# Regrouping the PSUM accumulators over four partition quadrants, with a reworked final merge and store of a column-sum kernel

A Trainium2 kernel in Tile, reviewed for correctness before it was run.

## The reference

~~~python
import numpy as np
def setup_inputs():
    batch, seq, dim = 32, 1024, 2048
    return {
        "grad_output": np.random.randn(batch, seq, dim).astype(np.float32),
    }
def reference(grad_output: np.ndarray) -> np.ndarray:
    return np.sum(grad_output, axis=(0, 1)).astype(np.float32)
import numpy as _np_drawn
_drawn = setup_inputs
def setup_inputs():
    _np_drawn.random.seed(23049383)
    return _drawn()
~~~

## The kernel before

This version passed the check below.

~~~python
from contextlib import ExitStack
import concourse.bass as bass
import concourse.tile as tile
from concourse import mybir
from concourse._compat import with_exitstack
P = 128
ROWS = 8
RING = 3
FOLDS = (3, 3, 3)
PAIR = 2
SINGLE = (2, 1)
PLACES = (0, 3, 8, 11, 6, 13, 14)
N = 512
HALF = 256
@with_exitstack
def kernel_body(
    ctx: ExitStack,
    tc: tile.TileContext,
    grad_output: bass.AP,
    out: bass.AP,
):
    nc = tc.nc
    fp32 = mybir.dt.float32
    D = out.shape[-1]
    flat = grad_output.rearrange("b s d -> (b s) d")
    R = flat.shape[0]
    G = P // 4
    W = ROWS * D
    tail_rows = sum(FOLDS) + PAIR + sum(SINGLE) + 1
    n_bulk = R // P // ROWS - (1 + tail_rows) // ROWS
    c1, c2 = 2 * N, 2 * N + 2 * HALF
    assert R % (P * ROWS) == 0 and tail_rows == 2 * ROWS - 1 and n_bulk % RING == 0
    assert D == c2 + 2 * HALF
    add = mybir.AluOpType.add
    def sb(name, cols):
        return nc.alloc_sbuf_tensor(name, [P, cols], fp32).ap()
    def ps(name):
        return nc.alloc_psum_tensor(name, [P, N], fp32).ap()
    ring = sb("ring", RING * W)
    sumrow = sb("sumrow", D)
    ones = sb("ones", P)
    zero = sb("zero", N)
    warm = sb("warm", 8)
    res1 = ring[:, (n_bulk - 1) % RING * W :][:, :N]
    res = ring[:, (n_bulk - 1) % RING * W + N :][:, : D - c1]
    acc1, acc2, acc3 = ps("acc1"), ps("acc2"), ps("acc3")
    ends = (c1, c2, D)
    sem = nc.alloc_semaphore
    full = [sem(f"full{s}") for s in range(RING)]
    fold_in = [sem(f"fold_in{k}") for k in range(len(FOLDS))]
    pair_in, paired = sem("pair_in"), sem("paired")
    summed, moved = sem("summed"), sem("moved")
    single_in = [sem(f"single_in{k}") for k in range(len(SINGLE))]
    part_in = [sem(f"part_in{k}") for k in range(3)]
    part_done = [sem(f"part_done{k}") for k in range(3)]
    part_res = [sem(f"part_res{k}") for k in range(3)]
    cons, folded, free, taken = sem("cons"), sem("folded"), sem("free"), sem("taken")
    stored, warm_in, first_in = sem("stored"), sem("warm_in"), sem("first_in")
    def wait(engine, semaphore, value):
        engine.wait_ge(semaphore, value).then_inc(semaphore, -value)
    def slot(s, r0, r1):
        return ring[:, s * W + r0 * D : s * W + r1 * D]
    row = 0
    def load(dst, m, semaphore):
        nonlocal row
        src = flat[row : row + m * P]
        row += m * P
        if m > 1:
            src = src.rearrange("(p m) d -> p (m d)", p=P)
        return nc.sync.dma_start(out=dst, in_=src).then_inc(semaphore, 16)
    tc.no_tile_sem_insts.add(load(sumrow[:], 1, first_in).ins.name)
    for i in range(RING):
        tc.no_tile_sem_insts.add(load(slot(i, 0, ROWS), ROWS, full[i]).ins.name)
    tc.close()
    tc.compile()
    for i in range(RING, n_bulk):
        nc.sync.wait_ge(free, i - RING + 2)
        load(slot(i % RING, 0, ROWS), ROWS, full[i % RING])
    sizes = FOLDS + (PAIR,) + SINGLE
    tail = []
    for k, semaphore in enumerate(fold_in + [pair_in] + single_in):
        s, q = divmod(PLACES[k], ROWS)
        if q == 0:
            nc.sync.wait_ge(free, n_bulk - RING + 2 + s)
        s = (n_bulk + s) % RING
        assert q + sizes[k] <= ROWS
        load(slot(s, q, q + sizes[k]), sizes[k], semaphore)
        tail.append(slot(s, q, q + sizes[k]))
    s, q = divmod(PLACES[-1], ROWS)
    last = slot((n_bulk + s) % RING, q, q + 1)
    for semaphore, c0, c in zip(part_in, (0,) + ends, ends):
        nc.sync.dma_start(out=last[:, c0:c], in_=flat[row:, c0:c]).then_inc(semaphore, 16)
    wait(nc.sync, free, 1 + n_bulk)
    nc.vector.memset(ones[:], 1.0).then_inc(warm_in, 1)
    nc.vector.memset(zero[:], 0.0).then_inc(cons, 1)
    def fold(rows, m):
        while m > 2:
            h = m // 2
            nc.vector.tensor_tensor(
                out=rows[:, : h * D], in0=rows[:, : h * D],
                in1=rows[:, (m - h) * D : m * D], op=add,
            )
            nc.vector.drain()
            m -= h
        wait(nc.vector, taken, 1)
        nc.vector.tensor_tensor(
            out=sumrow[:], in0=rows[:, :D], in1=rows[:, D : 2 * D], op=add
        ).then_inc(folded, 1)
    wait(nc.vector, first_in, 16)
    nc.vector.sem_inc(folded, 1)
    with nc.vector.Fori(0, n_bulk // RING):
        for s in range(RING):
            wait(nc.vector, full[s], 16)
            fold(slot(s, 0, ROWS), ROWS)
    for k, rows in enumerate(tail[: len(FOLDS)]):
        wait(nc.vector, fold_in[k], 16)
        fold(rows, FOLDS[k])
    pair = tail[len(FOLDS)]
    wait(nc.vector, pair_in, 16)
    nc.vector.tensor_tensor(
        out=pair[:, :D], in0=pair[:, :D], in1=pair[:, D:], op=add
    ).then_inc(paired, 1)
    wait(nc.vector, taken, 1)
    wait(nc.vector, summed, 1)
    nc.vector.tensor_copy(
        out=acc3[: 2 * G, :HALF], in_=acc2[: 2 * G, HALF:]
    ).then_inc(moved, 1)
    wait(nc.tensor, cons, 1)
    for sums, m in (acc1, P), (acc2, 2 * G):
        nc.tensor.matmul(
            sums[:m, :], lhsT=ones[:, :m], rhs=zero[:, :], start=True, stop=False,
            skip_group_check=True,
        )
    def matmul(sums, g, rhs, stop=False):
        return nc.tensor.matmul(
            sums[g * G : (g + 1) * G, :], lhsT=ones[:, :G], rhs=rhs, start=False,
            stop=stop, tile_position=(0, g * G), skip_group_check=True,
        )
    def sum_row(row):
        for h in range(2):
            matmul(acc1, 2 + h, row[:, h * N : (h + 1) * N])
        halves = row[:, c1:].rearrange("p (k h x) -> p h k x", k=2, x=HALF)
        for h in range(2):
            ins = matmul(acc2, h, halves[:, h, :, :])
        return ins
    def filler():
        nc.tensor.matmul(
            acc3[:, :], lhsT=ones[:], rhs=zero[:], start=True, stop=False,
            skip_group_check=True,
        )
    with nc.tensor.Fori(0, 1 + n_bulk):
        wait(nc.tensor, folded, 1)
        nc.tensor.sem_inc(free, 1)
        sum_row(sumrow).then_inc(taken, 1)
    with nc.tensor.Fori(0, len(FOLDS)):
        for _ in range(3):
            filler()
        wait(nc.tensor, folded, 1)
        sum_row(sumrow).then_inc(taken, 1)
    wait(nc.tensor, single_in[0], 16)
    for q in range(SINGLE[0]):
        sum_row(tail[-2][:, q * D : (q + 1) * D])
    wait(nc.tensor, paired, 1)
    sum_row(pair[:, :D])
    wait(nc.tensor, single_in[1], 16)
    sum_row(tail[-1]).then_inc(summed, 1)
    wait(nc.tensor, part_in[0], 16)
    for h in range(2):
        ins = matmul(acc1, 2 + h, last[:, h * N : (h + 1) * N], stop=True)
    ins.then_inc(part_done[0], 1)
    wait(nc.tensor, moved, 1)
    for k, sums in (1, acc2[:, :HALF]), (2, acc3[:, :HALF]):
        wait(nc.tensor, part_in[k], 16)
        for h in range(2):
            c0 = ends[k - 1] + h * HALF
            ins = matmul(sums, h, last[:, c0 : c0 + HALF], stop=True)
        ins.then_inc(part_done[k], 2)
    wait(nc.scalar, warm_in, 1)
    nc.scalar.copy(out=warm[:], in_=ones[:, :8])
    wait(nc.scalar, part_done[0], 1)
    nc.scalar.copy(out=res1[2 * G :, :], in_=acc1[2 * G :, :]).then_inc(part_res[0], 1)
    for k in (1, 2):
        c0 = ends[k - 1] - c1
        sums = (acc2, acc3)[k - 1]
        wait(nc.vector, part_done[k], 1)
        nc.vector.tensor_copy(
            out=res[:1, c0 : c0 + HALF], in_=sums[:1, :HALF]
        ).then_inc(part_res[k], 1)
        wait(nc.scalar, part_done[k], 1)
        nc.scalar.copy(
            out=res[:1, c0 + HALF : c0 + 2 * HALF], in_=sums[G : G + 1, :HALF]
        ).then_inc(part_res[k], 1)
    wait(nc.sync, part_res[0], 1)
    nc.sync.dma_start(
        out=out[:c1].rearrange("(g x) -> g x", x=N), in_=res1[2 * G :: G, :]
    ).then_inc(stored, 16)
    for k in (1, 2):
        c0, c = ends[k - 1], 2 * HALF
        wait(nc.sync, part_res[k], 2)
        nc.sync.dma_start(
            out=out[c0 : c0 + c].rearrange("(g x) -> g x", g=1),
            in_=res[:1, c0 - c1 : c0 - c1 + c],
        ).then_inc(stored, 16)
    wait(nc.sync, stored, 48)
_INS = ['grad_output']
_OUTS = [((2048,), 'float32')]
def kernel(**inputs):
    import numpy as _np
    import concourse.bacc as _bacc
    import concourse.tile as _tile
    from concourse import mybir as _mybir
    from concourse.bass_utils import run_bass_kernel_spmd as _run
    nc = _bacc.Bacc("TRN2", target_bir_lowering=False, num_devices=1)
    arrays, args = {}, []
    for name in _INS:
        a = _np.ascontiguousarray(inputs[name])
        if a.dtype.kind in "iu":
            a = a.astype(_np.int64)
        arrays[f"in_{name}_dram"] = a
        args.append(nc.dram_tensor(f"in_{name}_dram", a.shape, _mybir.dt.from_np(a.dtype), kind="ExternalInput").ap())
    for i, (shape, dtype) in enumerate(_OUTS):
        dt = _mybir.dt.from_np(_np.dtype(dtype))
        args.append(nc.dram_tensor(f"out_{i}_dram", shape, dt, kind="ExternalOutput").ap())
    with _tile.TileContext(nc) as tc:
        kernel_body(tc, *args)
    r = _run(nc, [arrays], core_ids=[0])
    got = tuple(r.results[0][f"out_{i}_dram"] for i in range(len(_OUTS)))
    return got[0]
~~~

## The change

The kernel sums a (32, 1024, 2048) gradient over its first two axes. The change keeps the whole running sum in one PSUM bank, `acc`, as four column groups on the four 32-partition quadrants, each group holding 256 columns of the left half and 256 of the right half of D. When the main sum is done, ScalarE copies the right half to `acc2`, where TensorE adds the last row's right half, and the left half to SBUF, where VectorE adds the last row's left half from `acc1`. The results then leave in two stores instead of three.

~~~diff
--- before.py
+++ after.py
@@ -3,16 +3,15 @@
 import concourse.tile as tile
 from concourse import mybir
 from concourse._compat import with_exitstack
 P = 128
+X = 256
 ROWS = 8
 RING = 3
 FOLDS = (3, 3, 3)
 PAIR = 2
 SINGLE = (2, 1)
 PLACES = (0, 3, 8, 11, 6, 13, 14)
-N = 512
-HALF = 256
 @with_exitstack
 def kernel_body(
     ctx: ExitStack,
     tc: tile.TileContext,
@@ -27,11 +26,13 @@
     G = P // 4
     W = ROWS * D
     tail_rows = sum(FOLDS) + PAIR + sum(SINGLE) + 1
     n_bulk = R // P // ROWS - (1 + tail_rows) // ROWS
-    c1, c2 = 2 * N, 2 * N + 2 * HALF
+    N = 2 * X
+    c1 = 4 * X
+    ends = (c1, c1 + N, D)
     assert R % (P * ROWS) == 0 and tail_rows == 2 * ROWS - 1 and n_bulk % RING == 0
-    assert D == c2 + 2 * HALF
+    assert D == c1 + 2 * N
     add = mybir.AluOpType.add
     def sb(name, cols):
         return nc.alloc_sbuf_tensor(name, [P, cols], fp32).ap()
     def ps(name):
@@ -40,21 +41,21 @@
     sumrow = sb("sumrow", D)
     ones = sb("ones", P)
     zero = sb("zero", N)
     warm = sb("warm", 8)
-    res1 = ring[:, (n_bulk - 1) % RING * W :][:, :N]
-    res = ring[:, (n_bulk - 1) % RING * W + N :][:, : D - c1]
-    acc1, acc2, acc3 = ps("acc1"), ps("acc2"), ps("acc3")
-    ends = (c1, c2, D)
+    left = sb("left", X)
+    res1 = ring[:, (n_bulk - 1) % RING * W :][:, :X]
+    res = ring[:, (n_bulk - 1) % RING * W + X :][:, : D - c1]
+    acc, acc1, acc2 = ps("acc"), ps("acc1"), ps("acc2")
     sem = nc.alloc_semaphore
     full = [sem(f"full{s}") for s in range(RING)]
     fold_in = [sem(f"fold_in{k}") for k in range(len(FOLDS))]
     pair_in, paired = sem("pair_in"), sem("paired")
-    summed, moved = sem("summed"), sem("moved")
+    summed, moved, left_in = sem("summed"), sem("moved"), sem("left_in")
     single_in = [sem(f"single_in{k}") for k in range(len(SINGLE))]
     part_in = [sem(f"part_in{k}") for k in range(3)]
     part_done = [sem(f"part_done{k}") for k in range(3)]
-    part_res = [sem(f"part_res{k}") for k in range(3)]
+    left_res, right_res = sem("left_res"), sem("right_res")
     cons, folded, free, taken = sem("cons"), sem("folded"), sem("free"), sem("taken")
     stored, warm_in, first_in = sem("stored"), sem("warm_in"), sem("first_in")
     def wait(engine, semaphore, value):
         engine.wait_ge(semaphore, value).then_inc(semaphore, -value)
@@ -120,42 +121,33 @@
     nc.vector.tensor_tensor(
         out=pair[:, :D], in0=pair[:, :D], in1=pair[:, D:], op=add
     ).then_inc(paired, 1)
     wait(nc.vector, taken, 1)
-    wait(nc.vector, summed, 1)
-    nc.vector.tensor_copy(
-        out=acc3[: 2 * G, :HALF], in_=acc2[: 2 * G, HALF:]
-    ).then_inc(moved, 1)
     wait(nc.tensor, cons, 1)
-    for sums, m in (acc1, P), (acc2, 2 * G):
+    def clear(sums):
         nc.tensor.matmul(
-            sums[:m, :], lhsT=ones[:, :m], rhs=zero[:, :], start=True, stop=False,
+            sums[:, :], lhsT=ones[:], rhs=zero[:], start=True, stop=False,
             skip_group_check=True,
         )
-    def matmul(sums, g, rhs, stop=False):
+    def matmul(sums, g, rhs, start=False, stop=False):
         return nc.tensor.matmul(
-            sums[g * G : (g + 1) * G, :], lhsT=ones[:, :G], rhs=rhs, start=False,
+            sums[g * G : (g + 1) * G, :], lhsT=ones[:, :G], rhs=rhs, start=start,
             stop=stop, tile_position=(0, g * G), skip_group_check=True,
         )
+    def groups(row):
+        return row.rearrange("p (k g x) -> p g k x", k=2, x=X)
     def sum_row(row):
-        for h in range(2):
-            matmul(acc1, 2 + h, row[:, h * N : (h + 1) * N])
-        halves = row[:, c1:].rearrange("p (k h x) -> p h k x", k=2, x=HALF)
-        for h in range(2):
-            ins = matmul(acc2, h, halves[:, h, :, :])
+        for g in range(4):
+            ins = matmul(acc, g, groups(row)[:, g, :, :])
         return ins
-    def filler():
-        nc.tensor.matmul(
-            acc3[:, :], lhsT=ones[:], rhs=zero[:], start=True, stop=False,
-            skip_group_check=True,
-        )
+    clear(acc)
     with nc.tensor.Fori(0, 1 + n_bulk):
         wait(nc.tensor, folded, 1)
         nc.tensor.sem_inc(free, 1)
         sum_row(sumrow).then_inc(taken, 1)
     with nc.tensor.Fori(0, len(FOLDS)):
         for _ in range(3):
-            filler()
+            clear(acc2)
         wait(nc.tensor, folded, 1)
         sum_row(sumrow).then_inc(taken, 1)
     wait(nc.tensor, single_in[0], 16)
     for q in range(SINGLE[0]):
@@ -164,45 +156,45 @@
     sum_row(pair[:, :D])
     wait(nc.tensor, single_in[1], 16)
     sum_row(tail[-1]).then_inc(summed, 1)
     wait(nc.tensor, part_in[0], 16)
-    for h in range(2):
-        ins = matmul(acc1, 2 + h, last[:, h * N : (h + 1) * N], stop=True)
+    for g in range(4):
+        ins = matmul(acc1[:, :X], g, groups(last)[:, g, 0, :], True, True)
     ins.then_inc(part_done[0], 1)
     wait(nc.tensor, moved, 1)
-    for k, sums in (1, acc2[:, :HALF]), (2, acc3[:, :HALF]):
+    for k in (1, 2):
         wait(nc.tensor, part_in[k], 16)
-        for h in range(2):
-            c0 = ends[k - 1] + h * HALF
-            ins = matmul(sums, h, last[:, c0 : c0 + HALF], stop=True)
+        for g in (2 * k - 2, 2 * k - 1):
+            ins = matmul(acc2[:, :X], g, groups(last)[:, g, 1, :], stop=True)
         ins.then_inc(part_done[k], 2)
     wait(nc.scalar, warm_in, 1)
     nc.scalar.copy(out=warm[:], in_=ones[:, :8])
-    wait(nc.scalar, part_done[0], 1)
-    nc.scalar.copy(out=res1[2 * G :, :], in_=acc1[2 * G :, :]).then_inc(part_res[0], 1)
+    wait(nc.scalar, summed, 1)
+    nc.scalar.copy(out=acc2[:, :X], in_=acc[:, X:]).then_inc(moved, 1)
+    nc.scalar.copy(out=left[:], in_=acc[:, :X]).then_inc(left_in, 1)
+    wait(nc.vector, left_in, 1)
+    wait(nc.vector, part_done[0], 1)
+    nc.vector.tensor_tensor(
+        out=res1[:, :], in0=left[:], in1=acc1[:, :X], op=add
+    ).then_inc(left_res, 1)
     for k in (1, 2):
-        c0 = ends[k - 1] - c1
-        sums = (acc2, acc3)[k - 1]
-        wait(nc.vector, part_done[k], 1)
-        nc.vector.tensor_copy(
-            out=res[:1, c0 : c0 + HALF], in_=sums[:1, :HALF]
-        ).then_inc(part_res[k], 1)
-        wait(nc.scalar, part_done[k], 1)
-        nc.scalar.copy(
-            out=res[:1, c0 + HALF : c0 + 2 * HALF], in_=sums[G : G + 1, :HALF]
-        ).then_inc(part_res[k], 1)
-    wait(nc.sync, part_res[0], 1)
+        for g, engine, copy in (
+            (2 * k - 2, nc.vector, nc.vector.tensor_copy),
+            (2 * k - 1, nc.scalar, nc.scalar.copy),
+        ):
+            wait(engine, part_done[k], 1)
+            copy(
+                out=res[:1, g * X : (g + 1) * X], in_=acc2[g * G : g * G + 1, :X]
+            ).then_inc(right_res, 1)
+    wait(nc.sync, left_res, 1)
     nc.sync.dma_start(
-        out=out[:c1].rearrange("(g x) -> g x", x=N), in_=res1[2 * G :: G, :]
+        out=out[:c1].rearrange("(g x) -> g x", x=X), in_=res1[::G, :]
     ).then_inc(stored, 16)
-    for k in (1, 2):
-        c0, c = ends[k - 1], 2 * HALF
-        wait(nc.sync, part_res[k], 2)
-        nc.sync.dma_start(
-            out=out[c0 : c0 + c].rearrange("(g x) -> g x", g=1),
-            in_=res[:1, c0 - c1 : c0 - c1 + c],
-        ).then_inc(stored, 16)
-    wait(nc.sync, stored, 48)
+    wait(nc.sync, right_res, 4)
+    nc.sync.dma_start(
+        out=out[c1:].rearrange("(g x) -> g x", g=1), in_=res[:1, :]
+    ).then_inc(stored, 16)
+    wait(nc.sync, stored, 32)
 _INS = ['grad_output']
 _OUTS = [((2048,), 'float32')]
 def kernel(**inputs):
     import numpy as _np
~~~

## The check

The check is the build for the chip, then a run in the instruction-level simulator with its race detector on. The run must end, and the outputs must be finite and agree with the reference within bounds. The ways it can end:

A. it passes
B. a data race: two accesses to the same memory (SBUF, PSUM or DRAM) that nothing orders, a PSUM bank conflict among them
C. a semaphore race: a wait that different increments can meet, or an increment or clear that is not ordered with a wait and can change what the wait sees
D. deadlock or hang: instructions wait on each other for ever, whether the build finds the cycle, the simulator stops, or the run times out
E. NaN or inf turns up in an output or on the way
F. wrong values: finite, but they differ from the reference by more than the check allows
G. a read of memory that was never written or still holds another tile's data, or an access out of bounds
H. the build refuses the kernel: no space, an operand or instruction that the hardware rules do not allow, or a check of the builder such as low-precision accumulation
I. the chip stops the program with an error

## The review, before the run

**PSUM bank `acc2`, the place that deserves the least trust.**
- The writers are `clear(acc2)` (nine times), then `nc.scalar.copy(out=acc2[:, :X], in_=acc[:, X:])`, then the matmuls of `for k in (1, 2)`.
- The clears precede the matmul carrying `summed` in TensorE order, and ScalarE waits on `summed`. TensorE waits on `moved` before it adds. These writes are ordered.
- After `part_done[1]`, VectorE reads partition 0 (quadrant 0) and ScalarE reads partition 32 (quadrant 1).
- TensorE may meanwhile run the k=2 matmuls into partitions 64-127 of the same bank. Only `part_in[2]` gates them, so nothing orders them against those reads.
- The old code put the two parts in separate banks, so this TensorE/reader overlap is new.
- No bytes are shared and the quadrants differ. The Trainium skill's PSUM page states that collisions are per bank and 32-partition quadrant, and that different quadrants of one bank run clean.
- The old version already let VectorE and ScalarE read two quadrants of one bank together. A checker that works by whole bank would flag the new overlap; one that follows the hardware rule would not.

**Accumulating onto ScalarE data.** The k=1,2 matmuls use `start=False`. Their written bits were set on all 128 partitions and 512 columns by `clear(acc2)`, and ScalarE writes leave bits alone, so the matmul adds. The old code relied on the same mechanism with a VectorE copy into `acc3`.

**`acc`.** `clear(acc)` sets all bits and zeros. Every `sum_row` then adds four [32, 512] outputs. ScalarE reads it only after `summed`, and TensorE never writes it again. Reading it with no stop flag matches the old early read of `acc2`.

**`acc1`.** The four matmuls use `start=True, stop=True`, one per quadrant, so none clears another's bits. All 128 × 256 elements that VectorE reads are written, and `part_done[0]` sits on the last one. No other engine touches this bank at that time.

**Indices.** `groups` maps column k·1024 + g·256 + x.
- `acc[g*32, :256]` holds columns g·256 onwards; `acc[g*32, 256:]` holds 1024 + g·256 onwards.
- `groups(last)[:, g, 0, :]` lies in 0..1023, covered by `part_in[0]`.
- With k=1, g=0,1 gives 1024..1535; with k=2, g=2,3 gives 1536..2047. These match `ends`.
- `res1[::G, :]` takes rows 0, 32, 64, 96 into `out[:1024]`. `res[:1, :]` is 1024 wide and goes to `out[1024:]`.

**Semaphores.**
- `taken`: 31 + 3 = 34 increments; VectorE waits 33 times in `fold` and once after the pair.
- `free` reaches 31 = `1 + n_bulk`, unchanged.
- `summed`, `moved`, `left_in`, `left_res` and `part_done[0]`: one increment and one wait each.
- `part_done[1]` and `part_done[2]`: +2, one wait each on VectorE and ScalarE, as before.
- `right_res`: two from each engine, and the wait is for 4, so only all of them satisfy it.
- `stored`: two stores, wait 32.

**Deadlock.** ScalarE needs `summed` and gives `moved`, then `left_in`. TensorE gives `summed` and `part_done[0]` before it waits on `moved`. VectorE needs `left_in` and `part_done[0]`. There is no cycle.

**Result buffers.** `res1` and `res` lie in ring slot 2. The tail uses slots 0 and 1 only ((30 + s) % 3 for s = 0, 1). The last bulk fold in slot 2 precedes both writers through `folded`, then `summed` or `taken`. The two column ranges are disjoint.

**Space and operands.**
- SBUF: 196608 + 8192 + 512 + 2048 + 32 + 1024 = 208416 bytes per partition, under about 212992 usable.
- PSUM: three full banks.
- The new `tensor_tensor` has one PSUM input, and PSUM writes are fp32.
- Tile columns 0, 32, 64, 96 were all used before.

**Numerics.** The sums stay fp32 and regroup only one final addition. Every element read is initialised.

Chances: A 83%, B 9%, C 1%, D 1%, E 1%, F 2%, G 1%, H 2%, I 0%.
Forecast: A.

## The result

The version passed the check. It also gave the right result on a Trainium2 chip.

## An earlier try

An earlier version of this change failed with a data race:

~~~text
PsumBankConflict: PSUM bank conflict (core 0): Activation READ(acc) and the earlier PE WRITE(acc) both use PSUM bank 0, partitions 0-31, and nothing orders them: the earlier instruction is PE instruction #163 and engine Activation is only synchronized with PE instructions through #162. Two engines may not access one 2048-byte PSUM bank within the same 32-partition quadrant at the same time, reads included and whether or not their bytes overlap (here partitions 0-31 on PE and 0-127 on Activation): the bank is one single-ported RAM per partition and the hardware does not arbitrate. On trn2 the NEFF runs to completion and NRT reports TRAINIUM_NC_ERROR_TYPE_PSUM_COLLISION (NRT_EXEC_COMPLETED_WITH_ERR, code 1004), a colliding read can return corrupted data and a colliding Activation or DVE write is mostly dropped; measured for every pairing of a PE write, an Activation read or write and a DVE read or write in one block, clean across quadrants and across banks. Order the two with a semaphore wait, or put them on different banks. (neuron-cc's scheduler fences such pairs, in a pass concourse does not run; Tile serializes the accesses to each PSUM bank.)
[cut]
~~~

From that version to this one:

~~~diff
--- before.py
+++ after.py
@@ -42,14 +42,15 @@
     ones = sb("ones", P)
     zero = sb("zero", N)
     warm = sb("warm", 8)
+    left = sb("left", X)
     res1 = ring[:, (n_bulk - 1) % RING * W :][:, :X]
     res = ring[:, (n_bulk - 1) % RING * W + X :][:, : D - c1]
-    acc, acc2 = ps("acc"), ps("acc2")
+    acc, acc1, acc2 = ps("acc"), ps("acc1"), ps("acc2")
     sem = nc.alloc_semaphore
     full = [sem(f"full{s}") for s in range(RING)]
     fold_in = [sem(f"fold_in{k}") for k in range(len(FOLDS))]
     pair_in, paired = sem("pair_in"), sem("paired")
-    summed, moved = sem("summed"), sem("moved")
+    summed, moved, left_in = sem("summed"), sem("moved"), sem("left_in")
     single_in = [sem(f"single_in{k}") for k in range(len(SINGLE))]
     part_in = [sem(f"part_in{k}") for k in range(3)]
     part_done = [sem(f"part_done{k}") for k in range(3)]
@@ -127,9 +128,9 @@
             sums[:, :], lhsT=ones[:], rhs=zero[:], start=True, stop=False,
             skip_group_check=True,
         )
-    def matmul(sums, g, rhs, stop=False):
+    def matmul(sums, g, rhs, start=False, stop=False):
         return nc.tensor.matmul(
-            sums[g * G : (g + 1) * G, :], lhsT=ones[:, :G], rhs=rhs, start=False,
+            sums[g * G : (g + 1) * G, :], lhsT=ones[:, :G], rhs=rhs, start=start,
             stop=stop, tile_position=(0, g * G), skip_group_check=True,
         )
     def groups(row):
@@ -157,7 +158,7 @@
     sum_row(tail[-1]).then_inc(summed, 1)
     wait(nc.tensor, part_in[0], 16)
     for g in range(4):
-        ins = matmul(acc[:, :X], g, groups(last)[:, g, 0, :], stop=True)
+        ins = matmul(acc1[:, :X], g, groups(last)[:, g, 0, :], True, True)
     ins.then_inc(part_done[0], 1)
     wait(nc.tensor, moved, 1)
     for k in (1, 2):
@@ -169,8 +170,12 @@
     nc.scalar.copy(out=warm[:], in_=ones[:, :8])
     wait(nc.scalar, summed, 1)
     nc.scalar.copy(out=acc2[:, :X], in_=acc[:, X:]).then_inc(moved, 1)
-    wait(nc.scalar, part_done[0], 1)
-    nc.scalar.copy(out=res1[:, :], in_=acc[:, :X]).then_inc(left_res, 1)
+    nc.scalar.copy(out=left[:], in_=acc[:, :X]).then_inc(left_in, 1)
+    wait(nc.vector, left_in, 1)
+    wait(nc.vector, part_done[0], 1)
+    nc.vector.tensor_tensor(
+        out=res1[:, :], in0=left[:], in1=acc1[:, :X], op=add
+    ).then_inc(left_res, 1)
     for k in (1, 2):
         for g, engine, copy in (
             (2 * k - 2, nc.vector, nc.vector.tensor_copy),
~~~

## Why

The earlier try shows one place where this change was fragile. It had no `acc1`. The last row's left half was added in place by `matmul(acc[:, :X], g, groups(last)[:, g, 0, :], stop=True)`, issued after the matmul that carries `summed`. ScalarE, released by that same `summed`, ran `nc.scalar.copy(out=acc2[:, :X], in_=acc[:, X:])`.

TensorE wrote columns 0–255 and ScalarE read columns 256–511, so no byte was shared. The tool still refused the pair, because both lay in "PSUM bank 0, partitions 0-31, and nothing orders them". The PE write it names must be the g=0 left matmul. After `summed`, TensorE wrote `acc` only in that loop, and g=0 is its group on partitions 0–31. ScalarE's other read of `acc` waited on `part_done[0]`, so the read at fault is the first copy.

**`acc` and `acc1`.** In the passing version the left matmuls go to `acc1[:, :X]`, a separate bank. The last PE write of `acc` is now in `sum_row(tail[-1]).then_inc(summed, 1)`. Both ScalarE copies out of `acc` come after `wait(nc.scalar, summed, 1)`, so every access is ordered while TensorE stays free to work on `acc1`. VectorE reads `acc1` after `wait(nc.vector, part_done[0], 1)`, and the increment sits on the last of the four matmuls.

Nothing clears `acc1` beforehand, so its matmuls must start their own groups, as the final `True, True` does. With `start=False` they would have relied on whatever the bank held (not run).

**Joining the two halves.** The sum from `acc` passes through SBUF in `left`, and the VectorE add reads only `acc1` from PSUM. The Trainium skill's page "PSUM — Partial Sum Buffer" allows a VectorE instruction at most one tensor input from PSUM and states that a second one reads as zeros. By that statement, `acc[:, :X]` could not be fed straight into that add. The waits on `left_in` and `part_done[0]` cover both inputs.

**`acc2`.** ScalarE seeds it and TensorE adds onto the seed. `clear(acc2)` runs before `summed`, so it cannot wipe the seed, and `wait(nc.tensor, moved, 1)` holds the adds until the seed is there.

The adds use `start=False`. The same skill page states that ScalarE writes leave the written-bits alone, so the bits set by the last clear make the matmuls accumulate. With `start=True` the right half would have held only the sum of the last 128 rows (not run).

The k=2 matmuls write partitions 64–127 while VectorE and ScalarE may still read partitions 0 and 32. No semaphore orders these, and the pass shows that the detector accepts them. The earlier message agrees: its rule is one bank within one quadrant, "clean across quadrants". A result read in the wrong quadrant before its own `part_done[k]` would have met that rule (not run).

**Semaphores.** VectorE and ScalarE each raise `right_res` twice, and the only wait is for 4, so no partial set can release the store. `stored` receives 2 × 16 and is awaited at 32.

**Not settled.** The earlier output reports one conflict and is cut, so it does not show whether that version had further faults. No run shows whether the cross-quadrant accesses to `acc2` really overlapped in time, or whether the change saves time.

## On a chip

A simulator pass leaves open whether the unordered accesses to different quadrants of `acc2` are clean on hardware. Here the result states that the version also gave the right answer on a Trainium2 chip, and the tool message reports such pairs measured clean across quadrants; whether they coincided in that chip run rests on nothing shown.

## The review in hindsight

The forecast of A was right. Two steps decided it. For `acc` the review wrote "ScalarE reads it only after `summed`, and TensorE never writes it again", which is exactly the property the earlier try lacked. For `acc2` it separated the k=2 writes on partitions 64–127 from the reads at partitions 0 and 32 and applied the rule by bank and quadrant, which the pass and the wording of the tool message both support.

One point was left unsaid. The review gave `acc2` the least trust, with reason, and `acc` four short sentences. It did not say that the choice of `acc1` is what keeps the left matmuls away from ScalarE's read of `acc`, although the earlier run shows that the two conflict when neither a separate bank nor a wait keeps them apart. The conclusion there was still correct and rested on lines of code.

## What to carry to other kernels

When a change lets one engine drain part of a PSUM bank while TensorE goes on adding to another part, compare bank and 32-partition quadrant, not bytes: disjoint columns of one bank still conflict within a quadrant. A semaphore on an earlier matmul orders nothing that TensorE issues after it, so list every later write to that bank and quadrant and find a wait for each, or move those writes to another bank or quadrant. If the late part gets its own bank with no seed copied into it, check that its first matmul in each quadrant starts the group and that the final VectorE add takes only one tensor input from PSUM.
